# A change to a kernel

A Trainium2 kernel in raw Bass. Each change is traced through the code before it is run; then its result is given, and at the end why.

## The inputs

From the reference program:

~~~python
D_MODEL = 1024
BATCH = 1
SEQ = 256
DEPTH = 2
N_A_LAYERS = DEPTH // 2
N_B_LAYERS = DEPTH - N_A_LAYERS
NSA_HEADS = 16
NSA_HEAD_DIM = D_MODEL // NSA_HEADS
NSA_KV_GROUPS = 2
NSA_HEADS_PER_GROUP = NSA_HEADS // NSA_KV_GROUPS
NSA_KV_WIDTH = NSA_KV_GROUPS * NSA_HEAD_DIM
NSA_GATE_WIDTH = 3 * NSA_HEADS
NSA_IN_WIDTH = D_MODEL + 6 * NSA_KV_WIDTH + NSA_GATE_WIDTH
CMP_BLOCK = 32
CMP_STRIDE = 16
CMP_MLP_HIDDEN = 128
SLC_BLOCK = 64
SLC_TOPK = 16
WINDOW = 512
NSA_Q_BLOCK = 64
FORCE_BONUS = 1000.0
DIFF_HEADS = 8
DIFF_HEAD_DIM = D_MODEL // (2 * DIFF_HEADS)
DIFF_V_DIM = 2 * DIFF_HEAD_DIM
DIFF_Q_BLOCK = 128
ROPE_THETA = 500000.0
ROPE_FRACTION = 4
D_FF = 2816
DEEPNORM_ALPHA = (2 * DEPTH) ** 0.25
DEEPNORM_BETA = (8 * DEPTH) ** -0.25
NORM_EPS = 1e-5
NEG = -1e30
kernel_name = 'yoco_nsa_diffattn_macaron_deepnorm'
~~~

The reference program's inputs, by name, type and shape:

~~~text
x: float32 [1, 256, 1024]
ffn1_w_gate: float32 [2, 1024, 2816]
ffn1_w_up: float32 [2, 1024, 2816]
ffn1_w_down: float32 [2, 2816, 1024]
ffn2_w_gate: float32 [2, 1024, 2816]
ffn2_w_up: float32 [2, 1024, 2816]
ffn2_w_down: float32 [2, 2816, 1024]
ln_g: float32 [2, 3, 1024]
ln_b: float32 [2, 3, 1024]
a_w_in: float32 [1, 1024, 1840]
a_cmp_pos_k: float32 [1, 32, 64]
a_cmp_w1_k: float32 [1, 2048, 128]
a_cmp_b1_k: float32 [1, 128]
a_cmp_w2_k: float32 [1, 128, 64]
a_cmp_pos_v: float32 [1, 32, 64]
a_cmp_w1_v: float32 [1, 2048, 128]
a_cmp_b1_v: float32 [1, 128]
a_cmp_w2_v: float32 [1, 128, 64]
a_w_out: float32 [1, 1024, 1024]
b_w_kv_shared: float32 [1024, 2048]
b_w_q: float32 [1, 1024, 1024]
b_lambda_q1: float32 [1, 64]
b_lambda_k1: float32 [1, 64]
b_lambda_q2: float32 [1, 64]
b_lambda_k2: float32 [1, 64]
b_subln_g: float32 [1, 128]
b_w_out: float32 [1, 1024, 1024]
~~~

## The kernel

This version passes the check below. Parts that the changes do not touch are left out, as marked.

~~~python
from contextlib import ExitStack
import concourse.bass as bass
from concourse import mybir
F32 = mybir.dt.float32
F32R = mybir.dt.float32r
BF16 = mybir.dt.bfloat16
ALU = mybir.AluOpType
ACT = mybir.ActivationFunctionType
AX = mybir.AxisListType
P = 128
SEQ, D, FF, DEPTH = 256, 1024, 2816, 2
TOKS = SEQ // P
# ... lines 13 to 31 left out
G_FULL = FF // 512
HALF = FF - 512 * G_FULL
UNITS_GU = 4 * G_FULL + 2
UNITS_DOWN = FT // 2
UNITS_FFN = UNITS_GU + UNITS_DOWN
DOWN_GROUPS = [[0, 1, 2], [3, 4, 5, 6], [7, 8, 9, 10]]
assert HALF == 256 and DOWN_GROUPS[-1][-1] == UNITS_DOWN - 1
STAGES = ["ffn0", "nsa_in", "nsa_out", "ffn1", "kv", "ffn2", "diff_q", "diff_out", "ffn3"]
STAGE_UNITS = {"nsa_in": 8, "nsa_out": 4, "kv": 8, "diff_q": 4, "diff_out": 4}
STAGE_UNITS.update({f"ffn{i}": UNITS_FFN for i in range(4)})
NORM_OF = {"ffn0": 0, "nsa_out": 1, "ffn1": 2, "ffn2": 3, "diff_out": 4, "ffn3": 5}
def attention_jobs(heads_per_turn):
    jobs, turns = [], []
    for tok in range(TOKS):
        for share in range(2):
            h0 = share * heads_per_turn
            per_job = 2 - tok
            sets = [list(range(h, h + per_job)) for h in range(h0, h0 + heads_per_turn, per_job)]
            jobs += [(len(turns), tok, heads, heads is sets[-1]) for heads in sets]
            turns.append((tok, share))
# ... lines 52 to 58 stand in the diff
    for i in range(len(jobs) + 3):
        yield i, i < len(jobs), 0 <= i - 2 < len(jobs), i - 3
def ends_turn(jobs, j, turn):
    return j >= 0 and jobs[j][3] and jobs[j][0] == turn
def jobs_through(jobs, turn):
    return sum(job[0] <= turn for job in jobs)
def count_events():
    unit, fill, turn = {}, {}, []
    n = 0
    for stage in STAGES:
        unit[stage] = n
        n += STAGE_UNITS[stage]
    e = 1
    for stage in STAGES:
# ... lines 73 to 83 left out
    for stage in STAGES:
# ... lines 85 to 87 left out
        if stage == "nsa_in":
# ... lines 89 to 91 left out
            four("qr", "nsa", 0)
            for i, _, tr, pv in job_steps(NSA_JOBS):
                if i == 0:
                    pair("q", 1)
                if tr:
                    turn.append(("p", "nsa", i - 2))
                if i == 3:
                    turn.append(("pc",))
                if 3 <= i < 7:
                    turn.append(("qr", "nsa", 1, i - 3))
                if i == TILE0_DONE["nsa"]:
                    pair("x", "nsa_o", 0)
            pair("x", "nsa_o", 1)
        if stage == "diff_q":
            for name in ("kr", "ks"):
                for tok in range(TOKS):
                    four(name, "diff", tok)
            four("qr", "diff", 0)
            for i, _, tr, pv in job_steps(DIFF_JOBS):
                if tr:
                    turn.append(("p", "diff", i - 2))
                for part in LATE_PARTS.get(i, ()):
                    turn.append(("qr", "diff", 1, part))
                if i == TILE0_DONE["diff"]:
                    pair("x", "diff_o", 0)
            pair("x", "diff_o", 1)
        if stage in NORM_OF and stage != "ffn3":
# ... lines 119 to 122 left out
UNIT_OF, FILL_OF, TURN_OF, SPLIT_OF = count_events()
def units_through(stage, g):
    if stage.startswith("ffn"):
        in_stage = min(4 * (g + 1), UNITS_GU) if g <= G_FULL else UNITS_FFN
    else:
        in_stage = 4 * (g + 1)
    return UNIT_OF[stage] + in_stage
TILE0_FILLS = {(s, g): e // TOKS + 1 for (s, g, tok), e in FILL_OF.items() if tok == 0}
N_UNITS = UNIT_OF["ffn3"] + UNITS_FFN
def unit_shape(n):
    stage = [s for s in STAGES if UNIT_OF[s] <= n][-1]
    j = n - UNIT_OF[stage]
    if stage.startswith("ffn"):
        return (4, 512) if j < 4 * G_FULL else (8, HALF) if j < UNITS_GU else (2, D)
    if stage in ("nsa_out", "diff_out"):
# ... lines 138 to 141 left out
def build_program(nc, x_in, const, squares_in, w_gates, w_ups, w_downs, ln_g, ln_b, w_in, w_out_a, cmp_pos, cmp_w1, cmp_b1,
                  cmp_w2, w_kv, w_q, lambdas, subln_g, w_out_b, out):
    with ExitStack() as ctx:
        def sb(name, shape, dt=F32, scope=ctx):
            return scope.enter_context(nc.sbuf_tensor(name, shape, dt))
        def sem(name):
            return ctx.enter_context(nc.semaphore(name))
# ... lines 149 to 155 left out
        norm_gb = sb("norm_gb", [P, 2, D])
        probs = norm_gb[:].rearrange("p a c -> p (a c)")[:, 0:1536].rearrange("p (j c) -> p j c", j=3)
        w1k = norm_gb[:].rearrange("p a (b h) -> p (a b) h", h=HID)
# ... lines 159 to 171 left out
        mean_var = sb("mean_var", [P, TOKS, 2])
        rstd = sb("rstd", [P, TOKS, 2])
# ... lines 174 to 191 left out
        nsa = ExitStack()
        with nsa:
            kv_a = sb("kv_a", [P, TOKS, KV_COLS], scope=nsa)
            nq = sb("nq", [P, TOKS, D], scope=nsa)
            nqs = sb("nqs", [P, NSA_HEADS, SEQ], F32R, nsa)
            nks = sb("nks", [P, 2, 2, NSA_GROUPS, SEQ], F32R, nsa)
            blk = sb("blk", [P, 2, CMP_BLOCK // 2, NSA_GROUPS * N_CMP], scope=nsa)
            w1v = sb("w1v", [P, CMP_BLOCK // 2, HID], scope=nsa)
            hid = sb("hid", [P, 2, NSA_GROUPS * N_CMP], scope=nsa)
            hid_rep = sb("hid_rep", [P, NSA_GROUPS, 8, 16], scope=nsa)
            kcb = sb("kcb", [P, NSA_GROUPS, 2, 16], scope=nsa)
            vcb = sb("vcb", [P, NSA_GROUPS, 8, DH], scope=nsa)
            cs = sb("cs", [P, TOKS, NSA_HEADS, 16], scope=nsa)
            cmax = sb("cmax", [P, TOKS, NSA_HEADS], scope=nsa)
            csum = sb("csum", [P, TOKS, NSA_HEADS], scope=nsa)
            pct = sb("pct", [P, 4, P], scope=nsa)
            gate = sb("gate", [P, TOKS, 3 * NSA_HEADS], scope=nsa)
# ... lines 209 to 236 left out
        lo_ready = sem("lo_ready")
        unit_used = sem("unit_used")
        tile0_full = sem("tile0_full")
        half_full = sem("half_full")
        half_ready = sem("half_ready")
        acc_free = sem("acc_free")
        silu_done = sem("silu_done")
        tr_full = sem("tr_full")
        tr_hi = sem("tr_hi")
        tr_free = [sem(f"tr_free{bank}") for bank in range(2)]
        beside_hi = sem("beside_hi")
        beside_ready = sem("beside_ready")
        k_dup = sem("k_dup")
# ... lines 250 to 255 stand in the diff
        hid_ready = sem("hid_ready")
        cmp_full = sem("cmp_full")
        cmp_ready = sem("cmp_ready")
        cs_full = sem("cs_full")
        cs_shifted = sem("cs_shifted")
        cs_copied = sem("cs_copied")
        cexp_done = sem("cexp_done")
        gate_exp = sem("gate_exp")
        score_full = sem("score_full")
        max_ready = sem("max_ready")
        exp_done = sem("exp_done")
        turn_full = sem("turn_full")
# ... lines 268 to 295 left out
        def _(sp):
# ... lines 297 to 300 left out
            def load(n, src, freed=None):
                if freed is not None:
                    sp.wait_ge(lo_ready, freed)
                elif n >= SLOTS:
                    sp.wait_ge(lo_ready, n - SLOTS + 1)
                sp.dma_start(weights(raw, n), src).then_inc(raw_in[n % SLOTS], 16)
            def load_ffn(stage):
                i = int(stage[3])
                n0 = UNIT_OF[stage]
# ... lines 310 to 322 left out
                for j in range(UNITS_DOWN):
                    load(n0 + UNITS_GU + j, rows(wd, 2 * P * j, 2, 0, D))
            def load_columns(stage, w, chunks):
                n = UNIT_OF[stage]
# ... lines 327 to 330 left out
            def load_rows(stage, w):
                for j in range(KT // 2):
                    load(UNIT_OF[stage] + j, rows(w, 2 * P * j, 2, 0, D))
            load_ffn("ffn0")
            load_columns("nsa_in", w_in, [(D, 512), (D + 512, KV_COLS - 512), (0, 512), (512, 512)])
            load_rows("nsa_out", w_out_a)
# ... lines 337 to 340 left out
            load_rows("diff_out", w_out_b)
            load_ffn("ffn3")
            sp.wait_ge(x_ready, 2 * len(NORM_OF) - 1)
# ... lines 344 to 350 left out
        def _(pool):
            step = [0]
            def link(ins):
                step[0] += 1
                ins.then_inc(pool_step, 1)
                pool.wait_ge(pool_step, step[0])
# ... lines 357 to 360 left out
                             (lam_in[:], lambdas.partition_broadcast(P)), (sub_g[:], subln_g.partition_broadcast(P))):
                pool.dma_start(dst, src).then_inc(small_in, 16)
            def load_norm(k):
                if k:
                    pool.wait_ge(x_ready, 2 * k)
                if k in (1, 4):
                    kind, jobs = ("nsa", NSA_JOBS) if k == 1 else ("diff", DIFF_JOBS)
                    pool.wait_ge(tr_full, TURN_OF["p", kind, len(jobs) - 1] + 1)
                for j, w in enumerate((ln_g, ln_b)):
                    pool.dma_start(norm_gb[:, j, :], w[k].partition_broadcast(P)).then_inc(norm_in, 16)
            def inverse_root(k):
                for tok in range(TOKS):
                    pool.wait_ge(stats_ready, 2 * k + tok + 1)
# ... lines 374 to 379 stand in the diff
                link(pool.tensor_tensor(a, r, bc(cos2[:, tok:tok + 1, :], P, heads, ROT), ALU.mult))
                link(pool.tensor_tensor(b, r, bc(sin2[:, tok:tok + 1, :], P, heads, ROT), ALU.mult))
                link(pool.tensor_tensor(v[:, :, 0:h], a[:, :, 0:h], b[:, :, h:ROT], ALU.subtract))
                return pool.tensor_tensor(v[:, :, h:ROT], b[:, :, 0:h], a[:, :, h:ROT], ALU.add)
            def split_units(n0, n1):
                for n in range(n0, n1):
                    slot, (k, c) = n % SLOTS, unit_shape(n)
                    pool.wait_ge(raw_in[slot], 16 * (n // SLOTS + 1))
                    pool.wait_ge(unit_used, n - SLOTS + 1)
                    hi = w_hi[:, slot, 0:k * c]
                    pool.tensor_copy(hi, raw[:, slot, 0:k * c]).then_inc(hi_ready, 1)
                    pool.wait_ge(hi_ready, n + 1)
                    pool.tensor_tensor(w_lo[:, slot, 0:k * c], raw[:, slot, 0:k * c], hi.bitcast(F32),
                                       ALU.subtract).then_inc(lo_ready, 1)
            def heads_of(v, tok, c0, heads):
                return v[:, tok, c0:c0 + heads * DH].rearrange("p (h d) -> p h d", d=DH)
            link(pool.memset(half_pow[:], -0.5))
# ... lines 397 to 399 left out
            pool.wait_ge(x_ready, 2)
            pool.dma_start(w1k, cmp_w1[0].rearrange("(l p) h -> p l h", p=P)).then_inc(w1_in, 16)
            pool.dma_start(w1v[:], cmp_w1[1].rearrange("(l p) h -> p l h", p=P)).then_inc(w1_in, 16)
            for tok in range(TOKS):
# ... lines 404 to 409 left out
                link(rotate(heads_of(kv_a, tok, KS, 2), tok, 2))
# ... lines 411 to 419 left out
            split_units(UNIT_OF["nsa_out"], UNIT_OF["nsa_out"] + 4)
            load_norm(1)
            inverse_root(1)
            load_norm(2)
            inverse_root(2)
            for tok in range(TOKS):
                pool.wait_ge(acc_free, FILL_OF["kv", 0, tok] + 1)
                if tok:
                    pool.wait_ge(rope_done, 5)
                rotate(heads_of(k_nat, tok, 0, 16), tok, 16).then_inc(rope_done, 1)
            load_norm(3)
            inverse_root(3)
            for tok in range(TOKS):
                pool.wait_ge(acc_free, FILL_OF["diff_q", 0, tok] + 1)
# ... lines 434 to 443 stand in the diff
            load_norm(5)
            inverse_root(5)
        @block.scalar
        def _(act):
            def split_unit(n, slot, in_count, used):
                act.wait_ge(raw_in[slot], in_count)
                if used is not None:
                    act.wait_ge(unit_used, used)
                k, c = unit_shape(n)
                act.activation(w_hi[:, slot, 0:k * c], raw[:, slot, 0:k * c], ACT.Copy).then_inc(hi_ready, 1)
            def split_units(n0, n1):
                for n in range(n0, min(n1, N_UNITS)):
                    split_unit(n, n % SLOTS, 16 * (n // SLOTS + 1), n - SLOTS + 1 if n >= SLOTS else None)
            def high_part(name, dst):
                act.wait_ge(tr_full, TURN_OF[name] + 1)
                act.activation(dst, trb[:, TURN_OF[name] % 2].rearrange("p (k c) -> p k c", c=P), ACT.Copy).then_inc(
                    tr_hi, 1)
            def copy_turned(name, dst):
                t = TURN_OF[name]
                act.wait_ge(tr_full, t + 1)
                act.activation(dst, trb[:, t % 2].rearrange("p (k c) -> p k c", c=P), ACT.Copy).then_inc(
                    tr_free[t % 2], 1)
            def copy_heads(name, tok, part, dst):
                copy_turned((*name, tok, part), dst[:, 4 * part:4 * part + 4, tok * P:(tok + 1) * P])
            def split_beside(k):
                act.wait_ge(rope_done, k + 1)
                dst, src = beside[k][:, :, 0, :], rotated[k]
                if len(src.shape) == 4:
                    for m in range(2):
                        ins = act.activation(dst[:, 2 * m:2 * m + 2], src[:, m], ACT.Copy)
                else:
                    ins = act.activation(dst, src, ACT.Copy)
                ins.then_inc(beside_hi, 1)
            def x_high(of, tok):
                for part in range(2):
                    high_part(("x", of, tok, part), xt_hi[:, 4 * part:4 * part + 4, tok * P:(tok + 1) * P])
            def ffn_stage(stage, pending):
                n0, e0, t0 = UNIT_OF[stage], FILL_OF[stage, 0, 0], TURN_OF["h", stage, 0, 0]
                pending()
                def silu(tok, c):
                    act.activation(sil[:, tok, 0:c], acc[:, 2 * tok, 0:c], ACT.Silu).then_inc(silu_done, 1)
                def h_high(t, bank, g, tok, k):
                    act.wait_ge(tr_full, t + 1)
                    act.activation(ht_hi[:, bass.ds(4 * g, k), tok * P:(tok + 1) * P],
                                   trb[:, bank, 0:k * P].rearrange("p (k c) -> p k c", c=P),
                                   ACT.Copy).then_inc(tr_hi, 1)
                with act.Fori(0, G_FULL - 1) as g:
                    act.wait_ge(tile0_full, g + TILE0_FILLS[stage, 0])
# ... lines 492 to 499 left out
                    h_high(2 * g + (t0 + 1), (t0 + 1) % 2, g, 1, 4)
                for g in (G_FULL - 1, G_FULL):
                    c = 512 if g < G_FULL else HALF
                    filled(act, stage, g, 0)
                    silu(0, c)
                    n = n0 + 4 * (g + 1)
                    split_units(n, n + c // 128 - 1)
                    if g == G_FULL:
                        h_high(t0 + 2 * g, t0 % 2, g, 0, c // P)
                    filled(act, stage, g, 1)
                    silu(1, c)
                    split_units(n + c // 128 - 1, n + c // 128)
                    for tok in range(TOKS):
                        if tok or g < G_FULL:
                            h_high(t0 + 2 * g + tok, (t0 + tok) % 2, g, tok, c // P)
                split_units(n0 + UNITS_GU + 4, n0 + UNITS_FFN + 2)
                if stage != "ffn3":
                    x_high(stage, 0)
                split_units(n0 + UNITS_FFN + 2, n0 + UNITS_FFN + 4)
            def exps(kind, jobs, i, base):
                turn, tok, heads, _ = jobs[i]
                width = P * (tok + 1)
                act.wait_ge(max_ready, base + i + 1)
                if i >= 3:
                    act.wait_ge(tr_full, TURN_OF["p", kind, i - 3] + 1)
                k = 0
                for h in heads:
                    for m in range(2):
                        ins = act.activation(probs[:, i % 3, k * width:(k + 1) * width],
                                             score_bank[i % 3][:, k * width:(k + 1) * width], ACT.Exp,
                                             bias=neg_max[:, i % 3, k:k + 1],
                                             accum_out=sums[:, tok, m, h:h + 1])
# ... lines 532 to 536 left out
            split_units(0, 4)
            ffn_stage("ffn0", lambda: x_high("start", 1))
            n0 = UNIT_OF["nsa_in"]
            x_high("ffn0", 1)
            split_units(n0 + 4, n0 + 8)
# ... lines 542 to 554 left out
            for tok in range(TOKS):
                ins = act.activation(gate[:, tok, :], kv_a[:, tok, GT:GT + 48], ACT.Exp, scale=-1.0)
            ins.then_inc(gate_exp, 1)
            for part in range(4):
                copy_heads(("qr", "nsa"), 0, part, nqs)
# ... lines 560 to 563 left out
            for i, sc, tr, pv in job_steps(NSA_JOBS):
                if tr:
                    copy_p("nsa", i - 2, npt)
                if i == 3:
                    copy_turned(("pc",), pct[:])
                if 3 <= i < 7:
                    copy_heads(("qr", "nsa"), 1, i - 3, nqs)
                if sc:
                    exps("nsa", NSA_JOBS, i, 0)
                if i == 1:
                    compressed_exp(1)
                    split_beside(3)
                if i == TILE0_DONE["nsa"]:
                    x_high("nsa_o", 0)
            x_high("nsa_o", 1)
            n0 = UNIT_OF["nsa_out"]
            split_units(n0 + 4, n0 + 6)
            x_high("nsa_out", 0)
            split_units(n0 + 6, n0 + 8)
            ffn_stage("ffn1", lambda: x_high("nsa_out", 1))
            n0 = UNIT_OF["kv"]
            x_high("ffn1", 1)
            split_units(n0 + 4, n0 + 12)
            ffn_stage("ffn2", lambda: None)
            n0 = UNIT_OF["diff_q"]
            x_high("ffn2", 1)
            for k in range(4, 6):
                split_beside(k)
            act.wait_ge(lam_sum, 1)
            act.activation(lam[:, 0:2], lam[:, 0:2], ACT.Exp).then_inc(lam_exp, 1)
            for part in (0, 2):
                copy_heads(("kr", "diff"), 0, part, dks[:, 0])
            split_beside(6)
            for part in (0, 2):
                copy_heads(("kr", "diff"), 1, part, dks[:, 0])
            for tok in range(TOKS):
                for part in (0, 2):
                    copy_heads(("ks", "diff"), tok, part, dks[:, 1])
            for part in (0, 2):
                copy_heads(("qr", "diff"), 0, part, dqs)
            split_beside(7)
            for i, sc, tr, pv in job_steps(DIFF_JOBS):
                if tr:
                    copy_p("diff", i - 2, dpt)
                for part in LATE_PARTS.get(i, ()):
# ... lines 609 to 617 stand in the diff
            n0 = UNIT_OF["diff_out"]
            split_units(n0 + 4, n0 + 6)
            x_high("diff_out", 0)
            split_units(n0 + 6, n0 + 8)
            ffn_stage("ffn3", lambda: x_high("diff_out", 1))
        @block.vector
        def _(dve):
            step = [0]
            def link(ins):
                step[0] += 1
                ins.then_inc(dve_step, 1)
                dve.wait_ge(dve_step, step[0])
            def split_unit(n, slot, ready):
                dve.wait_ge(hi_ready, ready)
                k, c = unit_shape(n)
                dve.tensor_tensor(w_lo[:, slot, 0:k * c], raw[:, slot, 0:k * c],
                                  w_hi[:, slot, 0:k * c].bitcast(F32), ALU.subtract).then_inc(lo_ready, 1)
            def split_units(n0, n1):
                for n in range(n0, min(n1, N_UNITS)):
                    split_unit(n, n % SLOTS, n + 1)
            def low_part(name, hi, lo):
                t = TURN_OF[name]
                dve.wait_ge(tr_hi, SPLIT_OF[name] + 1)
                dve.tensor_tensor(lo, trb[:, t % 2].rearrange("p (k c) -> p k c", c=P), hi.bitcast(F32),
                                  ALU.subtract).then_inc(tr_free[t % 2], 1)
# ... lines 643 to 646 left out
            def split_beside(k):
                dve.wait_ge(beside_hi, k + 1)
                hi, lo, src = beside[k][:, :, 0, :], beside[k][:, :, 1, :], rotated[k]
                if len(src.shape) == 4:
                    for m in range(2):
                        ins = dve.tensor_tensor(lo[:, 2 * m:2 * m + 2], src[:, m],
                                                hi[:, 2 * m:2 * m + 2].bitcast(F32), ALU.subtract)
                else:
                    ins = dve.tensor_tensor(lo, src, hi.bitcast(F32), ALU.subtract)
# ... lines 656 to 659 left out
                dve.tensor_copy(dst, trb[:, t % 2].rearrange("p (k c) -> p k c", k=k)).then_inc(tr_free[t % 2], 1)
            def norm(stage, tok):
                k = NORM_OF[stage]
                group = G_FULL + 1 if stage.startswith("ffn") else 0
                e = FILL_OF[stage, group, tok]
                filled(dve, stage, group, tok)
                dve.scalar_tensor_tensor(y[:, tok, :], x[:, tok, :], ALPHA,
                                         acc[:, 2 * tok:2 * tok + 2].rearrange("p a c -> p (a c)"),
                                         ALU.mult, ALU.add).then_inc(acc_free, 1)
                dve.wait_ge(acc_free, e + 1)
                for half in range(2):
                    ins = dve.bn_stats(stats[:, tok, half, :], y[:, tok, half * 512:(half + 1) * 512])
                link(ins)
# ... lines 673 to 681 stand in the diff
                n0, e0, s0 = UNIT_OF[stage], FILL_OF[stage, 0, 0], SPLIT_OF["h", stage, 0, 0]
                t0 = TURN_OF["h", stage, 0, 0]
                i0 = 2 * (G_FULL + 1) * int(stage[3])
                pending()
                def gated(i, tok, c):
                    dve.wait_ge(silu_done, i + 1)
                    dve.scalar_tensor_tensor(h_nat[:, tok, 0:c], sil[:, tok, 0:c], 0.5, acc[:, 2 * tok + 1, 0:c],
                                             ALU.mult, ALU.mult).then_inc(acc_free, 1)
                def h_low(s, bank, g, tok, k):
                    dve.wait_ge(tr_hi, s + 1)
                    dve.tensor_tensor(ht_lo[:, bass.ds(4 * g, k), tok * P:(tok + 1) * P],
                                      trb[:, bank, 0:k * P].rearrange("p (k c) -> p k c", c=P),
                                      ht_hi[:, bass.ds(4 * g, k), tok * P:(tok + 1) * P].bitcast(F32),
                                      ALU.subtract).then_inc(tr_free[bank], 1)
# ... lines 696 to 704 left out
                for g in (G_FULL - 1, G_FULL):
# ... lines 706 to 708 left out
                    split_units(n, n + c // 128 - 1)
# ... lines 710 to 712 left out
                    split_units(n + c // 128 - 1, n + c // 128)
# ... lines 714 to 716 left out
                split_units(n0 + UNITS_GU + 4, n0 + UNITS_FFN)
                norm(stage, 0)
                split_units(n0 + UNITS_FFN, n0 + UNITS_FFN + 2)
                if stage != "ffn3":
                    x_low(stage, 0)
                split_units(n0 + UNITS_FFN + 2, n0 + UNITS_FFN + 3)
# ... lines 723 to 726 left out
                split_units(n0 + UNITS_FFN + 3, n0 + UNITS_FFN + 4)
            def last_norm():
                tok, k, e = 1, NORM_OF["ffn3"], FILL_OF["ffn3", G_FULL + 1, 1]
                halves = [slice(half * 512, (half + 1) * 512) for half in range(2)]
                for half, cols in enumerate(halves):
# ... lines 732 to 735 left out
                    ins = dve.scalar_tensor_tensor(y[:, tok, cols], x[:, tok, cols], ALPHA, acc[:, 2 * tok + half],
                                                   ALU.mult, ALU.add)
                    link(ins)
                    ins = dve.bn_stats(stats[:, tok, half, :], y[:, tok, cols])
                link(ins)
                dve.bn_aggr(mean_var[:, tok, :], stats[:, tok].rearrange("p a b -> p (a b)")).then_inc(stats_ready, 1)
                dve.wait_ge(stats_ready, 2 * k + tok + 1)
                dve.wait_ge(norm_in, 32 * (k + 1))
                for cols in halves:
                    ins = dve.scalar_tensor_tensor(y[:, tok, cols], y[:, tok, cols], mean_var[:, tok, 0:1],
                                                   norm_gb[:, 0, cols], ALU.subtract, ALU.mult)
                link(ins)
                dve.wait_ge(rstd_ready, 2 * k + tok + 1)
                for cols in halves:
                    dve.scalar_tensor_tensor(x[:, tok, cols], y[:, tok, cols], rstd[:, tok, 1:2], norm_gb[:, 1, cols],
                                             ALU.mult, ALU.add).then_inc(half_ready, 1)
            def out_stage(stage):
                n = UNIT_OF[stage] + 4
                norm(stage, 0)
                split_units(n, n + 2)
                x_low(stage, 0)
                split_units(n + 2, n + 3)
                norm(stage, 1)
                split_units(n + 3, n + 4)
# ... lines 760 to 772 left out
            split_units(0, 4)
            ffn_stage("ffn0", lambda: x_low("start", 1))
            n0 = UNIT_OF["nsa_in"]
# ... lines 776 to 781 left out
            link(dve.memset(kcb[:], 0.0))
            for tok in range(TOKS):
# ... lines 784 to 786 left out
                split_units(n0 + 4 + 2 * tok, n0 + 6 + 2 * tok)
            for k in range(2):
                split_beside(k)
            for b in range(2):
                t = TURN_OF["kc", b]
                dve.wait_ge(tr_full, t + 1)
                for g in range(NSA_GROUPS):
                    for r in range(2):
                        rr = slice(r * DH, (r + 1) * DH)
                        lanes = trb[rr, t % 2, g * SEQ:(g + 1) * SEQ].rearrange("p (c l r) -> p c l r", l=8, r=2)
                        for a in range(2):
                            ins = dve.tensor_tensor(
                                blk[rr, b, 8 * a:8 * a + 8, g * N_CMP:(g + 1) * N_CMP],
                                lanes[:, a:a + N_CMP, :, r].rearrange("p c l -> p l c"),
                                bc(pos_sb[rr, b, 8 * a:8 * a + 8].unsqueeze(2), DH, 8, N_CMP), ALU.add)
                ins.then_inc(tr_free[t % 2], 1)
            def queries_out(tok):
                filled(dve, "nsa_in", 1, tok)
                dve.tensor_scalar(nq[:, tok, :], acc[:, 2 * tok:2 * tok + 2].rearrange("p a c -> p (a c)"),
                                  DH ** -0.5, None, ALU.mult).then_inc(acc_free, 1)
# ... lines 807 to 824 left out
            for g in range(NSA_GROUPS):
                ins = dve.tensor_tensor(vcb[:, g], bc(aux[:, 1, 64 + g * DH:64 + (g + 1) * DH].unsqueeze(1), P, 8, DH),
                                        bc(heads8, P, 8, DH), ALU.mult)
# ... lines 828 to 831 left out
            link(dve.tensor_scalar(gates, gates, 1.0, None, ALU.add))
            dve.reciprocal(gates, gates)
            queries_out(1)
            def compressed_shift(tok):
                dve.wait_ge(cs_full, tok + 1)
                dve.tensor_tensor(cs[:, tok], aux[:, tok, 0:256].rearrange("p (h c) -> p h c", c=16),
                                  bc(cmp_mask[:, tok:tok + 1, :], P, NSA_HEADS, 16), ALU.add).then_inc(cs_copied, 1)
                dve.wait_ge(cs_copied, tok + 1)
                link(dve.tensor_reduce(cmax[:, tok, :], cs[:, tok], AX.X, ALU.max))
                dve.tensor_tensor(cs[:, tok], cs[:, tok], bc(cmax[:, tok, :].unsqueeze(2), P, NSA_HEADS, 16),
                                  ALU.subtract).then_inc(cs_shifted, 1)
            def compressed_share(tok):
                dve.wait_ge(cexp_done, tok + 1)
                link(dve.tensor_reduce(csum[:, tok, :], cs[:, tok], AX.X, ALU.add))
                link(dve.reciprocal(csum[:, tok, :], csum[:, tok, :]))
                link(dve.scalar_tensor_tensor(csum[:, tok, :], csum[:, tok, :], cst[:, C_ANY + tok:C_ANY + tok + 1],
                                              gate[:, tok, 0:NSA_HEADS], ALU.mult, ALU.mult))
            def nsa_mix(turn):
# ... lines 850 to 853 left out
                link(dve.reciprocal(share[:, :, 0:8], sums[:, tok, :, heads]))
                link(dve.tensor_tensor(share[:, :, 0:8], share[:, :, 0:8],
                                       gate[:, tok, NSA_HEADS:].rearrange("p (m h) -> p m h", m=2)[:, :, heads],
                                       ALU.mult))
# ... lines 858 to 861 left out
                for to, (bank, f) in zip(dst, parts):
                    ins = dve.tensor_tensor(to, bank.rearrange("p (h d) -> p h d", d=DH),
                                            bc(f.unsqueeze(2), P, 8, DH), ALU.mult)
                ins.then_inc(turn_read, 1)
                dve.wait_ge(turn_read, turn + 1)
                link(dve.tensor_tensor(o, o, dst[1], ALU.add))
                dve.tensor_tensor(o, o, dst[2], ALU.add).then_inc(turn_mixed, 1)
            compressed_shift(0)
            for i, sc, tr, pv in job_steps(NSA_JOBS):
# ... lines 871 to 882 left out
                if i == TILE0_DONE["nsa"]:
                    x_low("nsa_o", 0)
            x_low("nsa_o", 1)
            out_stage("nsa_out")
            ffn_stage("ffn1", lambda: x_low("nsa_out", 1))
            n0 = UNIT_OF["kv"]
            x_low("ffn1", 1)
            for tok in range(TOKS):
# ... lines 891 to 893 left out
                split_units(n0 + 4 + 2 * tok, n0 + 6 + 2 * tok)
            for tok in range(TOKS):
# ... lines 896 to 898 left out
                split_units(n0 + 8 + 2 * tok, n0 + 10 + 2 * tok)
            ffn_stage("ffn2", lambda: None)
            n0 = UNIT_OF["diff_q"]
            x_low("ffn2", 1)
            link(dve.tensor_tensor(lam_pr, lam_in[:, 0:4:2, :], lam_in[:, 1:4:2, :], ALU.mult))
            dve.tensor_reduce(lam[:, 0:2], lam_pr, AX.X, ALU.add).then_inc(lam_sum, 1)
            for k in range(4, 6):
                split_beside(k)
            def diff_queries_out(tok):
                filled(dve, "diff_q", 0, tok)
                dve.wait_ge(beside_ready, 5 + tok)
                dve.tensor_scalar(dq[:, tok, :], acc[:, 2 * tok:2 * tok + 2].rearrange("p a c -> p (a c)"),
                                  DH ** -0.5, None, ALU.mult).then_inc(acc_free, 1)
            diff_queries_out(0)
            dve.wait_ge(lam_exp, 1)
            link(dve.tensor_tensor(lam[:, 2:3], lam[:, 0:1], lam[:, 1:2], ALU.subtract))
            dve.tensor_scalar(lam[:, 3:4], lam[:, 2:3], LAMBDA_INIT, None, ALU.add)
            def copy_heads(name, tok, part, dst):
                copy_turned((name, "diff", tok, part), dst[:, 4 * part:4 * part + 4, tok * P:(tok + 1) * P])
# ... lines 918 to 927 left out
            for part in (1, 3):
                copy_heads("qr", 0, part, dqs)
            split_beside(7)
            def diff_read(turn):
# ... lines 932 to 934 left out
                link(dve.reciprocal(share[:, :, 0:4], sums[:, tok, :, heads]))
                link(dve.tensor_scalar(share[:, 1, 0:4], share[:, 1, 0:4], lam[:, 3:4], None, ALU.mult))
                dve.wait_ge(turn_full, len(NSA_TURNS) + turn + 1)
                for m, dst in enumerate(diff_parts(turn)):
                    ins = dve.tensor_tensor(dst, acc[:, 2 + m].rearrange("p (h d) -> p h d", d=DIFF_V),
                                            bc(share[:, m, 0:4].unsqueeze(2), P, 4, DIFF_V), ALU.mult)
# ... lines 941 to 944 left out
                        for v in (dq[:, tok, g * 512:(g + 1) * 512], branch[0])]
            def diff_subtract(turn):
                o, t = diff_parts(turn)
                dve.wait_ge(turn_read, len(NSA_TURNS) + turn + 1)
                link(dve.tensor_tensor(o, o, t, ALU.subtract))
                link(dve.tensor_tensor(t, o, o, ALU.mult))
                link(dve.tensor_reduce(rms[:, 0, turn, :], t, AX.X, ALU.add))
                dve.tensor_scalar(rms[:, 0, turn, :], rms[:, 0, turn, :], 1.0 / DIFF_V, EPS, ALU.mult, ALU.add).then_inc(
                    rms_ready, 1)
            def diff_norm(turn):
                o, _ = diff_parts(turn)
                dve.wait_ge(rms_pow, turn + 1)
                link(dve.tensor_tensor(o, o, bc(rms[:, 1, turn, :].unsqueeze(2), P, 4, DIFF_V), ALU.mult))
# ... lines 958 to 964 stand in the diff
                for turn in range(last):
                    if ends_turn(DIFF_JOBS, pv - 1, turn):
                        diff_subtract(turn)
                    if ends_turn(DIFF_JOBS, pv - NORM_LAG[turn], turn):
# ... lines 969 to 981 stand in the diff
        @block.tensor
        def _(pe):
            def three(out_ap, s_hi, s_lo, hi, lo, first, last):
                pe.matmul(out_ap, s_hi, hi, start=first, stop=False)
                pe.matmul(out_ap, s_hi, lo, start=False, stop=False)
                return pe.matmul(out_ap, s_lo, hi, start=False, stop=last)
            def columns_unit(n, j, tok):
                hi, lo = weights(w_hi, n), weights(w_lo, n)
                cols = hi.shape[2]
                for k in range(4):
                    kt = 4 * (j % 2) + k
                    ins = three(acc[:, 2 * tok + j // 2, 0:cols], xt_hi[:, kt, tok * P:(tok + 1) * P],
# ... lines 994 to 1014 left out
            def run_units(tok, n0, js, emit, ready=None, between=None):
                for pos, j in enumerate(js):
# ... lines 1017 to 1019 left out
                    if tok == 0:
                        pe.wait_ge(lo_ready, n + 1 if ready is None else ready + pos)
# ... lines 1022 to 1037 left out
            def turn_x(stage, tok):
                pe.wait_ge(x_ready, 2 * NORM_OF[stage] + tok + 1)
                turn_wide(("x", stage, tok), x[:, tok, :])
            def copied(*name):
                t = TURN_OF[name]
                pe.wait_ge(tr_free[t % 2], t // 2 + 1)
# ... lines 1044 to 1049 left out
            def group(tok, e, n0, js, emit, between=None, operand=None):
                open_acc(e)
                if operand is not None:
                    for part in range(2):
                        copied(*operand, part)
                finish(tok, run_units(tok, n0, js, emit, between=between))
            def ffn_stage(stage, turn_rest, operand, next_x):
                n0, e0, t0 = UNIT_OF[stage], FILL_OF[stage, 0, 0], TURN_OF["h", stage, 0, 0]
# ... lines 1058 to 1062 left out
                for part in range(2):
                    copied(*operand, 1, part)
# ... lines 1065 to 1084 left out
                for i, js in enumerate(DOWN_GROUPS):
                    if i == len(DOWN_GROUPS) - 1:
                        for tok in range(TOKS):
                            copied("h", stage, G_FULL, tok)
                    ins = run_units(0, n0 + UNITS_GU, js, emit, between={
# ... lines 1090 to 1095 left out
                    if stage == "ffn3" and i == len(DOWN_GROUPS) - 1:
                        for half in range(2):
                            for j in js:
                                ins = emit(n0 + UNITS_GU + j, j, 1, [half])
# ... lines 1100 to 1104 left out
                    ins = run_units(1, n0 + UNITS_GU, js, emit, between={
# ... lines 1106 to 1108 left out
            def out_stage(stage, o_name):
                n0, e = UNIT_OF[stage], FILL_OF[stage, 0, 0]
                emit = rows_unit(xt_hi, xt_lo, KT)
                turns = len(NSA_TURNS) if stage == "nsa_out" else len(NSA_TURNS) + len(DIFF_TURNS)
                jobs = len(NSA_JOBS) if stage == "nsa_out" else len(NSA_JOBS) + len(DIFF_JOBS)
                src = nq if stage == "nsa_out" else dq
# ... lines 1115 to 1138 left out
            def values(kind, jobs, j, base, pt_sb, v_of, width, first, per_turn):
# ... lines 1140 to 1142 left out
                copied("p", kind, j)
# ... lines 1144 to 1162 left out
            n0 = UNIT_OF["nsa_in"]
# ... lines 1164 to 1171 left out
            def swap_halves(name, of, src):
                t = TURN_OF[name]
                copied(*of)
                pe.wait_ge(tr_free[t % 2], t // 2)
                pe.matmul(trb[:, t % 2], swap, src, start=True, stop=True).then_inc(tr_full, 1)
            def hidden(b):
                copied("kc", b)
# ... lines 1179 to 1200 left out
            def compressed_scores(tok):
                for part in range(2):
                    copied("q", tok, part)
# ... lines 1204 to 1218 left out
            compressed_scores(0)
            for part in range(4):
                turn_heads(("qr", "nsa"), 0, part, 2)
            def nsa_first(turn_no):
                tok, g = NSA_TURNS[turn_no]
                if turn_no:
                    pe.wait_ge(turn_read, turn_no)
                else:
                    pe.wait_ge(cs_copied, 2)
                    copied("pc")
                pe.matmul(aux[:, 1], pct[:, 2 * tok + g, :], vcb[:, g].rearrange("p h d -> p (h d)"), start=True,
                          stop=True)
# ... lines 1231 to 1239 stand in the diff
                if i == 2:
                    pe.wait_ge(cs_copied, 1)
                if sc:
                    scores(NSA_JOBS, i, 0, lambda h, m: nqs[:, h], lambda h, m, part: nks[:, part, m, h // 8])
                if i == 0:
                    turn_q(1)
                if i == 1:
                    compressed_scores(1)
                if tr:
                    turn_p("nsa", i - 2, 0)
                if i == 3:
                    pe.wait_ge(cexp_done, 2)
                    turn(("pc",), [cs[:, tok, 8 * g:8 * g + 8].rearrange("p h c -> p (h c)")
                                   for tok in range(TOKS) for g in range(NSA_GROUPS)])
                if 3 <= i < 7:
                    turn_heads(("qr", "nsa"), 1, i - 3, 3)
                if pv >= 0:
                    values("nsa", NSA_JOBS, pv, 0, npt,
                           lambda h, m, kb: kv_a[:, kb, (VS, VW)[m] + (h // 8) * DH:(VS, VW)[m] + (h // 8 + 1) * DH],
                           DH, nsa_first, 8)
                if i == TILE0_DONE["nsa"]:
                    pe.wait_ge(turn_mixed, 2)
                    turn_wide(("x", "nsa_o", 0), nq[:, 0, :])
            out_stage("nsa_out", "nsa_o")
            ffn_stage("ffn1", lambda: turn_x("nsa_out", 1), ("x", "nsa_out"), True)
            n0, e = UNIT_OF["kv"], FILL_OF["kv", 0, 0]
# ... lines 1266 to 1270 left out
            n0, e = UNIT_OF["diff_q"], FILL_OF["diff_q", 0, 0]
            def swap_keys(parts):
                for tok, part in parts:
                    swap_halves(("ks", "diff", tok, part), ("kr", "diff", tok, part),
                                dks[:, 0, 4 * part:4 * part + 4, tok * P:(tok + 1) * P])
            parts = [(tok, part) for tok in range(TOKS) for part in range(4)]
            group(0, e, n0, range(4), columns_unit,
                  {3: lambda: turn_x("ffn2", 1)}, ("x", "ffn2", 0))
            group(1, e + 1, n0, range(4), columns_unit,
                  {1: lambda: [turn_heads(("kr", "diff"), tok, part, 4 + tok) for tok, part in parts[:4]],
                   2: lambda: [turn_heads(("kr", "diff"), tok, part, 4 + tok) for tok, part in parts[4:]],
                   3: lambda: swap_keys(parts[:4])}, ("x", "ffn2", 1))
            swap_keys(parts[4:])
            for part in range(4):
                turn_heads(("qr", "diff"), 0, part, 6)
            pe.wait_ge(acc_free, e + 1)
            base = len(NSA_JOBS)
            def diff_first(turn_no):
# ... lines 1289 to 1297 stand in the diff
                if sc:
                    scores(DIFF_JOBS, i, base, lambda h, m: dqs[:, 8 * m + h],
                           lambda h, m, part: dks[:, part, 8 * m + h])
                if tr:
                    turn_p("diff", i - 2, base)
                for part in LATE_PARTS.get(i, ()):
                    turn_heads(("qr", "diff"), 1, part, 7)
                if pv >= 0:
                    values("diff", DIFF_JOBS, pv, base, dpt,
                           lambda h, m, kb: v_b[:, kb, h * DIFF_V:(h + 1) * DIFF_V], DIFF_V, diff_first, 4)
                if i == TILE0_DONE["diff"]:
                    pe.wait_ge(turn_mixed, len(NSA_TURNS) + 2)
                    turn_wide(("x", "diff_o", 0), dq[:, 0, :])
            out_stage("diff_out", "diff_o")
            ffn_stage("ffn3", lambda: turn_x("diff_out", 1), ("x", "diff_out"), False)
# ... lines 1313 to 1320 left out
    for tok in range(TOKS):
# ... lines 1322 to 1368 left out
~~~

## The check

Each version is built for the chip and then run in the instruction-level simulator with its race detector on. The run must end, and the outputs must be finite and agree with the reference within bounds. A version can fail by a data race, a semaphore race, a deadlock, NaN or inf, wrong values, a read of memory that it has not written, or a refusal by the build. The simulator fills memory that was never written with NaN and refuses most reads of bytes that still belong to an earlier tile.

## Change 1, to the kernel above

~~~diff
--- before.py
+++ after.py
@@ -52,7 +52,7 @@
     return jobs, turns
 NSA_JOBS, NSA_TURNS = attention_jobs(NSA_HEADS // 2)
 DIFF_JOBS, DIFF_TURNS = attention_jobs(DIFF_HEADS // 2)
-DIFF_POOL_UNITS, DIFF_UNIT_STEPS = 2, (12, 13)
+LAST_UNIT_STEP = 12
 TILE0_DONE = {"nsa": 14, "diff": 9}
 LATE_PARTS = {2: (0, 1), 3: (2, 3)}
 def job_steps(jobs):
@@ -250,6 +250,7 @@
         x_ready = sem("x_ready")
         stats_ready = sem("stats_ready")
         rstd_ready = sem("rstd_ready")
+        centred = sem("centred")
         masks_ready = sem("masks_ready")
         rope_done = sem("rope_done")
         hid_full = sem("hid_full")
@@ -374,6 +375,11 @@
                     link(pool.tensor_scalar(rstd[:, tok, 0:1], mean_var[:, tok, 1:2], EPS, None, ALU.add))
                     pool.tensor_tensor(rstd[:, tok, 1:2], rstd[:, tok, 0:1], half_pow[:, 0:1],
                                        ALU.pow).then_inc(rstd_ready, 1)
+                    if tok == 0:
+                        pool.wait_ge(rstd_ready, 2 * k + 1)
+                        pool.wait_ge(centred, k + 1)
+                        pool.scalar_tensor_tensor(x[:, 0, :], y[:, 0, :], rstd[:, 0, 1:2], norm_gb[:, 1, :],
+                                                  ALU.mult, ALU.add).then_inc(x_ready, 1)
             def rotate(v, tok, heads):
                 a, b = rope_a[:, 0:heads], rope_b[:, 0:heads]
                 r, h = v[:, :, 0:ROT], ROT // 2
@@ -434,10 +440,12 @@
                 if tok:
                     pool.wait_ge(rope_done, 7)
                 rotate(heads_of(dq, tok, 0, 16), tok, 16).then_inc(rope_done, 1)
-            split_units(UNIT_OF["diff_out"], UNIT_OF["diff_out"] + DIFF_POOL_UNITS)
+            split_units(UNIT_OF["diff_out"], UNIT_OF["diff_out"] + 2)
             for k in range(len(DIFF_TURNS)):
                 pool.wait_ge(rms_ready, k + 1)
                 pool.tensor_tensor(rms[:, 1, k, :], rms[:, 0, k, :], half_pow[:], ALU.pow).then_inc(rms_pow, 1)
+                if k == 1:
+                    split_units(UNIT_OF["diff_out"] + 2, UNIT_OF["diff_out"] + 3)
                 if k == len(DIFF_TURNS) - 2:
                     load_norm(4)
             inverse_root(4)
@@ -609,9 +617,8 @@
                     copy_heads(("qr", "diff"), 1, part, dqs)
                 if sc:
                     exps("diff", DIFF_JOBS, i, len(NSA_JOBS))
-                if i in DIFF_UNIT_STEPS:
-                    k = DIFF_POOL_UNITS + DIFF_UNIT_STEPS.index(i)
-                    split_units(n0 + 4 + k, n0 + 5 + k)
+                if i == LAST_UNIT_STEP:
+                    split_units(n0 + 7, n0 + 8)
                 if i == TILE0_DONE["diff"]:
                     x_high("diff_o", 0)
             x_high("diff_o", 1)
@@ -673,9 +680,14 @@
                 dve.bn_aggr(mean_var[:, tok, :], stats[:, tok].rearrange("p a b -> p (a b)")).then_inc(stats_ready, 1)
                 dve.wait_ge(stats_ready, 2 * k + tok + 1)
                 dve.wait_ge(norm_in, 32 * (k + 1))
-                link(dve.scalar_tensor_tensor(y[:, tok, :], y[:, tok, :], mean_var[:, tok, 0:1], norm_gb[:, 0, :],
-                                              ALU.subtract, ALU.mult))
+                ins = dve.scalar_tensor_tensor(y[:, tok, :], y[:, tok, :], mean_var[:, tok, 0:1], norm_gb[:, 0, :],
+                                               ALU.subtract, ALU.mult)
+                if tok == 0:
+                    ins.then_inc(centred, 1)
+                    return
+                link(ins)
                 dve.wait_ge(rstd_ready, 2 * k + tok + 1)
+                dve.wait_ge(x_ready, 2 * k + 1)
                 dve.scalar_tensor_tensor(x[:, tok, :], y[:, tok, :], rstd[:, tok, 1:2], norm_gb[:, 1, :],
                                          ALU.mult, ALU.add).then_inc(x_ready, 1)
             def ffn_stage(stage, pending):
@@ -958,7 +970,7 @@
                 dve.scalar_tensor_tensor(o, o, 1.0 - LAMBDA_INIT, bc(sub_g[:].unsqueeze(1), P, 4, DIFF_V),
                                          ALU.mult, ALU.mult).then_inc(turn_mixed, 1)
             last = len(DIFF_TURNS) - 1
-            NORM_LAG = (4, 2, 2)
+            NORM_LAG = (3, 2, 2)
             for i, sc, tr, pv in job_steps(DIFF_JOBS):
                 if sc:
                     maxima(DIFF_JOBS, i, len(NSA_JOBS))
@@ -969,13 +981,11 @@
                         diff_norm(turn)
                 if pv >= 0 and DIFF_JOBS[pv][3]:
                     diff_read(DIFF_JOBS[pv][0])
-                if i - 1 in DIFF_UNIT_STEPS:
-                    k = DIFF_POOL_UNITS + DIFF_UNIT_STEPS.index(i - 1)
-                    split_units(n0 + 4 + k, n0 + 5 + k)
                 if i == TILE0_DONE["diff"]:
                     x_low("diff_o", 0)
             diff_subtract(last)
             diff_norm(last)
+            split_units(n0 + 7, n0 + 8)
             x_low("diff_o", 1)
             out_stage("diff_out")
             ffn_stage("ffn3", lambda: x_low("diff_out", 1))
@@ -1231,9 +1241,11 @@
             pe.wait_ge(masks_ready, 2)
             pe.wait_ge(acc_free, e + 3)
             for i, sc, tr, pv in job_steps(NSA_JOBS):
-                if i in (0, 8):
+                if i < 8 and i % 2 == 0:
+                    copied("qr", "nsa", 0, i // 2)
+                if i == 8:
                     for part in range(4):
-                        copied("qr", "nsa", i // 8, part)
+                        copied("qr", "nsa", 1, part)
                 if i == 0:
                     for m in range(2):
                         copied("ks", m)
@@ -1289,9 +1301,12 @@
                 if turn_no:
                     pe.wait_ge(turn_read, len(NSA_TURNS) + turn_no)
             for i, sc, tr, pv in job_steps(DIFF_JOBS):
-                if i in (0, 4):
+                if i in (0, 2):
+                    for m in range(2):
+                        copied("qr", "diff", 0, 2 * m + i // 2)
+                if i == 4:
                     for part in range(4):
-                        copied("qr", "diff", i // 4, part)
+                        copied("qr", "diff", 1, part)
                 if i == 0:
                     for tok, part in parts:
                         copied("ks", "diff", tok, part)
~~~

### Trace

1. The hunks in order.
- Constants: LAST_UNIT_STEP = 12 replaces DIFF_POOL_UNITS and DIFF_UNIT_STEPS.
- New semaphore `centred`.
- Pool `inverse_root`: for tok 0 it writes `x[:, 0, :]` and increments `x_ready`.
- Pool diff section: units diff_out+0 and +1 as before, and +2 after power k = 1.
- ACT: only unit diff_out+3, at i = 12.
- DVE `norm`: tok 0 returns after centring; tok 1 gains a wait on `x_ready`.
- DVE: NORM_LAG[0] goes from 4 to 3.
- DVE: the low parts of two units leave the loop, and one is issued after `diff_norm(last)`.
- PE: the NSA and diff query waits are spread by part.

2. Pool's norm for tok 0. Could it read `y` or `norm_gb` too early? It waits `centred >= k+1`, incremented by the DVE instruction that wrote `y[:, 0]` after `norm_in >= 32*(k+1)`. It waits `rstd_ready >= 2k+1` for its own rstd. All operands are in SBUF, so the engine's lack of PSUM access does not matter. `mean_var` was read by both engines before this point. The RAW edges are closed.

3. `x_ready` now has two incrementers. For k = 0, Pool gives 1, and DVE waits `x_ready >= 1` before its tok 1 instruction gives 2. For k = 1, Pool has already passed `x_ready >= 2` before loading ln_g. For k = 5, tok 0 gives 11 and `sp.wait_ge(x_ready, 2 * len(NORM_OF) - 1)` asks 11; tok 1 uses `half_ready`. The counts are ordered.

4. Are the old readers of `x[:, 0]` and the next writer of `y[:, 0]` ordered? DVE reads x into y before `stats_ready`, which Pool waits on. The next norm's DVE write to `y[:, 0]` follows DVE's own wait on Pool's `x_ready`. PE's earlier turns of x precede the fill through the copied operands. Load k+1 into `norm_gb` waits `x_ready >= 2(k+1)`, which covers both readers. Closed.

5. Can this stall? Pool's tok 0 step waits only for DVE's centring, which waits only for the load issued before `inverse_root`. DVE's tok 1 then waits for Pool's tok 0, and Pool's tok 1 root waits for the statistics that DVE signals before its `x_ready` wait. There is no cycle. `inverse_root(4)` still follows `load_norm(4)`.

6. PE query waits. NSA tok 0 jobs hold heads 2i and 2i+1. At i = 0, 2, 4, 6 the waits name parts 0, 1, 2, 3, each four heads wide, so job 1 uses part 0 and job 7 uses part 3. At i = 8 all of tok 1's parts are awaited. Diff jobs 0 and 1 use heads 0 to 3 in both m, hence parts 0 and 2; jobs 2 and 3 use parts 1 and 3. `2 * m + i // 2` gives exactly these. Tok 1 begins at job 4. Later turns raise `tr_free`, but the thresholds are monotone. Closed.

7. Diff schedule by hand. Turns 0 to 3 end at jobs 1, 3, 7 and 11; there are 12 jobs and steps 0 to 14, with pv = i - 3. `diff_subtract(0)` runs at i = 5, (1) at i = 7, (2) at i = 11. `diff_norm(0)` with lag 3 runs at i = 7, (1) at i = 8, (2) at i = 12. Norm 0 comes before subtract 1 and has its power from k = 0. Both tile 0 norms precede i = 9. The smaller lag is sound: `diff_norm(0)` touches only `o`, the root and `sub_g`.

8. Shared counter `hi_ready`. Let D = UNIT_OF["diff_out"]. Pool for unit D+2 executes `tensor_copy(...).then_inc(hi_ready, 1)` and then `pool.wait_ge(hi_ready, n + 1)`, threshold D+3. ACT for unit D+3 executes an activation with `.then_inc(hi_ready, 1)`. After Pool's first two units the counter is D+2. Is ACT's increment held until Pool's D+2 copy is complete? If not, ACT's increment alone reaches D+3 and meets Pool's wait.

9. Paths from Pool to ACT at i = 12. Pool's order is power 0, power 1, copy of D+2, then power 2. The next Pool signal after the copy that DVE awaits is `rms_pow` 3, in `diff_norm(2)` at DVE step 12. ACT's last score wait is `max_ready` for job 11, signalled at DVE step 11. The last power awaited before that is `rms_pow` 2, in `diff_norm(1)` at i = 8, and power 1 is issued before the copy.

10. Paths through PE. PE's `diff_first(3)` at step 11 waits for `diff_read(2)`, done at DVE step 10, again before `rms_pow` 3. ACT's `copy_p` for job 10 waits on a PE transpose, whose printed predecessors are exps and transpose copies. `diff_subtract(2)` sends `rms_ready` but does not await its power. None leads back to Pool's copy of D+2. The `copy_p` and `turn_p` bodies are partly left out; their visible calls name no Pool signal.

11. Paths through weights. ACT's `split_unit` waits `raw_in` and `unit_used >= D+3-SLOTS+1`. The SP load of D+3 waits `lo_ready >= D+3-SLOTS+1`. SLOTS is left out. Pool and ACT split four diff_out units' worth of ring ahead of use, so SLOTS is at least 4, and these thresholds reach at most unit D-1's retirement. They do not need D+2's split. Also, `hi_ready` is not awaited by ACT at all.

12. In the earlier split, Pool's only two units came before power 0, and `diff_norm(0)` awaited that power before later maxima released ACT, so ACT's increments at steps 12 and 13 were ordered. The move of D+2 behind power 1 loses that chain. In likely timing Pool copies D+2 around steps 7 to 9, well before step 12, so values would probably be right. The order is still only timing.

13. `lo_ready`: DVE's D+3 low part follows `diff_norm(last)`, which awaits `rms_pow` 4, after Pool's D+2 low part in program order. Each of those instructions awaits its inputs, and Pool FIFO plus the awaited signal on power 3 covers Pool's low part. DVE's `hi_ready >= D+4` needs both copies.

14. Weighing. The x handoff, the query waits and the lag close. Pool's `hi_ready >= D+3` can be met by ACT's unordered increment, which is a semaphore race by definition. Wrong values would need an unusual schedule, and no cycle appears. The forecast is a report of a semaphore race on `hi_ready` in the diff section; the doubt lies in left-out lines and in how the detector treats timing.

Verdict before the run: it fails with a semaphore race (chance of passing: 19 in 100).

### Result

The version was refused by the build.

~~~text
ValueError: I-399: Engine Pool is invalid for TensorScalarPtr instruction. Must be DVE. A scalar_tensor_tensor runs only on the Vector engine (DVE), and the compiler refuses the program. Use nc.vector.scalar_tensor_tensor
  line 1381, in kernel: build_program(nc, *args)
  line 351, in build_program: @block.gpsimd
  line 404, in _: inverse_root(0)
  line 381, in inverse_root: pool.scalar_tensor_tensor(x[:, 0, :], y[:, 0, :], rstd[:, 0, 1:2], norm_gb[:, 1, :],
~~~

## Trying a fix

The message refuses `pool.scalar_tensor_tensor` at line 381, reached by `inverse_root(0)`: I-399, the TensorScalarPtr instruction, must be on DVE. Change 1 added that call for `x[:, 0, :]`; no step names the refusal, since step 2 considered only the operands' memory. This repair keeps the root multiply and bias add on Pool. `tensor_tensor`, which Pool already runs in `rotate`, does both with `bc`, and `link` orders the second after the first. `x_ready` stays on the second. No other printed Pool call uses `scalar_tensor_tensor`. The race of steps 8 to 10 would show next: ACT's increment for unit diff_out+3 can satisfy Pool's `hi_ready` wait for unit diff_out+2. ACT must first wait for count `n0 + 7`, which includes Pool's copy, so that line is mended too.

~~~diff
--- before.py
+++ after.py
@@ -379,6 +379,6 @@
                         pool.wait_ge(rstd_ready, 2 * k + 1)
                         pool.wait_ge(centred, k + 1)
-                        pool.scalar_tensor_tensor(x[:, 0, :], y[:, 0, :], rstd[:, 0, 1:2], norm_gb[:, 1, :],
-                                                  ALU.mult, ALU.add).then_inc(x_ready, 1)
+                        link(pool.tensor_tensor(x[:, 0:1, :], y[:, 0:1, :], bc(rstd[:, 0:1, 1:2], P, 1, D), ALU.mult))
+                        pool.tensor_tensor(x[:, 0:1, :], x[:, 0:1, :], norm_gb[:, 1:2, :], ALU.add).then_inc(x_ready, 1)
             def rotate(v, tok, heads):
                 a, b = rope_a[:, 0:heads], rope_b[:, 0:heads]
@@ -619,4 +619,5 @@
                     exps("diff", DIFF_JOBS, i, len(NSA_JOBS))
                 if i == LAST_UNIT_STEP:
+                    act.wait_ge(hi_ready, n0 + 7)
                     split_units(n0 + 7, n0 + 8)
                 if i == TILE0_DONE["diff"]:
~~~

Pool now issues only a form it already uses, and `link` separates the two instructions on `x`. `x_ready` still rises once per tile, so its thresholds stand. ACT's new wait orders its `hi_ready` increment behind Pool's copy, whose own inputs need nothing from ACT's step 12, so no cycle appears. The risks are the helper `bc`, whose body is left out, on a one-row shape, and a left-out reader or alias of `y`. They look small. Chance of passing: 82 in 100.

The patched version passed the check.

The run confirms that Pool accepts both `tensor_tensor` calls and that the patched version passes; it was not run on a chip. The patch cures the refusal and keeps the root multiply and bias add of tile 0's norm on Pool, at the price of one more Pool instruction and a second write of `x[:, 0]`. No run tested `act.wait_ge(hi_ready, n0 + 7)` alone, so neither the race nor the need for the wait is proven. The wait gives up ACT's freedom to split diff_out+3 before Pool's copy.

## Why change 1 failed

The deciding rule comes from the message: a `scalar_tensor_tensor` runs only on the Vector engine. It concerns the pairing of engine and instruction, so waits, shapes and memory play no part. Before the change this step of the norm was a `dve.` call for both tiles, and Pool computed only the root, with `tensor_scalar` on immediates and `tensor_tensor`.

On a chip. The build refuses this version, so no program exists and nothing reaches a chip.

The trace in hindsight. Step 2 went wrong. It tested the new Pool line with "All operands are in SBUF, so the engine's lack of PSUM access does not matter", and took legal memory for a legal instruction. In the printed kernel every earlier `scalar_tensor_tensor` is a `dve.` call, while Pool's printed elementwise calls are `tensor_tensor`, `tensor_copy`, `memset` and `tensor_scalar` with immediates. That was a cue to question the move, not proof of a refusal.

Steps 8 to 12 argued a second fault, on `hi_ready`. The build stopped first, so no run shows it. The patched version orders the pair: with `n0` at diff_q and four units in that stage, ACT's wait asks for D+3, which Pool's copy of unit D+2 must have supplied. That fits the suspicion but does not confirm it. Step 14 forecast that race and called the x handoff closed without weighing a refusal, which comes before any schedule.

To carry over. When a change moves an instruction from the Vector engine to Pool, check first that Pool may run that very instruction, apart from whether its operands lie in SBUF. A `scalar_tensor_tensor` is refused there, whereas the patched version's `tensor_tensor` multiply and add are accepted.
